# A change to a kernel

A Trainium2 kernel in Tile. Each change is traced through the code before it is run; then its result is given, and at the end why.

## The inputs

From the reference program:

~~~python
D_MODEL = 1024
BATCH = 1
SEQ = 512
DEPTH = 2
GRID_W = 64
CTX_LEN = 256
CHUNK = 64
RMS_EPS = 1e-6
MIX_W = D_MODEL
GLA_W = MIX_W // 4
GLA_HEAD_V = 64
GLA_HEADS = GLA_W // GLA_HEAD_V
GLA_HEAD_K = GLA_HEAD_V // 2
GLA_KDIM = GLA_HEADS * GLA_HEAD_K
GLA_RANK = 16
GLA_GATE_TAU = 16.0
SSD_W = MIX_W // 2
SSD_HEAD_DIM = 64
SSD_HEADS = SSD_W // SSD_HEAD_DIM
SSD_GROUPS = 2
SSD_STATE = 128
SSD_CONV_W = 5
SSD_CONV_CH = SSD_W + 2 * SSD_GROUPS * SSD_STATE
RET_W = MIX_W - GLA_W - SSD_W
RET_HEAD_DIM = 64
RET_HEADS = RET_W // RET_HEAD_DIM
ROPE_BASE = 10000.0
GLA_COLS = 2 * GLA_KDIM + 2 * GLA_W + 2 * GLA_RANK
SSD_COLS = SSD_W + SSD_CONV_CH + 2 * SSD_HEADS
RET_COLS = 4 * RET_W
IN_COLS = GLA_COLS + SSD_COLS + RET_COLS
FFN_HIDDEN = -(-8 * D_MODEL // (3 * 256)) * 256
kernel_name = "hybrid_gla_ssd_retention_dit_block"
_drawn_inputs = setup_inputs
def setup_inputs(seed: int = 0) -> dict:
    key = jax.random.key(seed)
    ks = jax.random.split(key, 24)
    f32 = jnp.float32
    nrm = lambda k, shape, s: jax.random.normal(k, shape, f32) * s
    gain = lambda k, shape: 1.0 + 0.05 * jax.random.normal(k, shape, f32)
    D = D_MODEL
    dt = jnp.exp(jax.random.uniform(ks[17], (DEPTH, 2, SSD_HEADS), f32)
                 * (math.log(0.1) - math.log(0.001)) + math.log(0.001))
    return {
        "x": nrm(ks[0], (BATCH, SEQ, D), 1.0),
        "c": nrm(ks[1], (BATCH, D), 1.0),
        "ctx": nrm(ks[2], (BATCH, CTX_LEN, D), 1.0),
        "c_ctx": nrm(ks[3], (D,), 1.0),
        "ada_w": nrm(ks[4], (DEPTH, D, 6 * D), D ** -0.5),
        "ada_b": nrm(ks[5], (DEPTH, 6 * D), 0.02),
        "norm_mix_pre": gain(ks[6], (DEPTH, D)),
        "norm_mix_post": gain(ks[7], (DEPTH, D)),
        "norm_ffn_pre": gain(ks[8], (DEPTH, D)),
        "norm_ffn_post": gain(ks[9], (DEPTH, D)),
        "w_in": nrm(ks[10], (DEPTH, D, IN_COLS), D ** -0.5),
        "w_out": nrm(ks[11], (DEPTH, MIX_W, D), MIX_W ** -0.5),
        "gla_gate_up": nrm(ks[12], (DEPTH, 2, GLA_RANK, GLA_KDIM), GLA_RANK ** -0.5),
        "gla_gate_b": nrm(ks[13], (DEPTH, 2, GLA_KDIM), 0.1),
        "gla_norm": gain(ks[14], (DEPTH, GLA_W)),
        "ssd_conv_w": nrm(ks[15], (DEPTH, SSD_CONV_W, SSD_CONV_CH), SSD_CONV_W ** -0.5),
        "ssd_conv_b": nrm(ks[16], (DEPTH, SSD_CONV_CH), 0.02),
        "ssd_dt_bias": dt + jnp.log(-jnp.expm1(-dt)),
        "ssd_a_log": jnp.log(jax.random.uniform(ks[18], (DEPTH, 2, SSD_HEADS), f32, 1.0, 16.0)),
        "ssd_d": gain(ks[19], (DEPTH, SSD_HEADS)),
        "ssd_norm": gain(ks[20], (DEPTH, SSD_W)),
        "ret_norm": gain(ks[21], (DEPTH, RET_W)),
        "ffn_w13": nrm(ks[22], (DEPTH, D, 2 * FFN_HIDDEN), D ** -0.5),
        "ffn_w2": nrm(ks[23], (DEPTH, FFN_HIDDEN, D), FFN_HIDDEN ** -0.5),
    }
def setup_inputs(seed=0):
    import zlib
    import numpy as np
    out = dict(_drawn_inputs(seed))
    spreads = {}
    factors = {'gla_gate_b': 2.769,
     'gla_norm': 3.218,
     'ssd_conv_b': 4.548,
     'ssd_d': 8.0,
     'ret_norm': 3.39}
    for name, (base, spread) in spreads.items():
        noise = np.random.default_rng([zlib.crc32(name.encode()), seed]).standard_normal(out[name].shape)
        drawn = base * np.exp(spread * noise) if base else spread * noise
        out[name] = __import__('jax').numpy.asarray(drawn.astype(out[name].dtype))
    for name, factor in factors.items():
        out[name] = (out[name] * factor).astype(out[name].dtype)
    return out
~~~

## The kernel

This version passes the check below. Parts that the changes do not touch are left out, as marked.

~~~python
from contextlib import ExitStack
import numpy as np
import concourse.bacc as bacc
import concourse.bass as bass
import concourse.tile as tile
from concourse import mybir
from concourse._compat import with_exitstack
from concourse.bass_utils import run_bass_kernel_spmd
F32 = mybir.dt.float32
F32R = mybir.dt.float32r
U8 = mybir.dt.uint8
AF = mybir.ActivationFunctionType
ALU = mybir.AluOpType
AX = mybir.AxisListType
PSUM = bass.MemoryType.PSUM
DRAM = bass.MemoryType.DRAM
D = 1024
TL, TC = 512, 256
T = TL + TC
NL = 2
FF = 2816
NF = FF // 128
EPS = 1e-6
LAT = (0, TL)
CTX = (TL, TC)
LEVELS = [64, 32, 16, 8, 4, 2, 1]
C_SSD, C_RET = 800, 2352
def _constants():
# ... lines 29 to 51 left out
    cols = np.tile(np.arange(64), TL // 64).astype(np.float32)
# ... lines 53 to 70 left out
CST, COFF, MSK = _constants()
NC0 = sum(COFF[k][1] for k in ("ident", "sel2"))
@with_exitstack
def tile_backbone(ctx: ExitStack, tc: tile.TileContext, a: dict, out: bass.AP, dbg=None):
    nc = tc.nc
    V, S, G, PE, DMA = nc.vector, nc.scalar, nc.gpsimd, nc.tensor, nc.sync
    dbg = dbg or {}
    pp = ctx.enter_context(tc.tile_pool(name="pp", bufs=1))
    wp = ctx.enter_context(tc.tile_pool(name="wp", bufs=2))
    dp = ctx.enter_context(tc.tile_pool(name="dp", bufs=1, space=DRAM))
    psm = ctx.enter_context(tc.tile_pool(name="psm", bufs=2, space=PSUM))
    psx = ctx.enter_context(tc.tile_pool(name="psx", bufs=5, space=PSUM))
    psa = ctx.enter_context(tc.tile_pool(name="psa", bufs=1, space=PSUM))
    def mm():
        return psm.tile([128, 512], F32, tag="mm", name="mm")
    def px():
        return psx.tile([128, 512], F32, tag="px", name="px")
    def pt(pool, tag, shape, dt=F32, bufs=None):
        kw = {} if bufs is None else {"bufs": bufs}
        return pool.tile(shape, dt, tag=tag, name=tag, **kw)
    def pool(name, bufs=1, side="left"):
        return tc.tile_pool(name=name, bufs=bufs, side=side, reuse_waits="tile")
    st_ = ctx.enter_context(ExitStack())
    sp = st_.enter_context(pool("start", side="right"))
    cst = pt(pp, "cst", [128, CST.shape[1]])
    crow = pt(sp, "crow", [16, 128])
# ... lines 97 to 101 left out
    def C(k, shape=None, **ax):
        o, n = COFF[k]
        v = cst[:, o:o + n]
        return v.rearrange(shape, **ax) if shape else v
# ... lines 106 to 167 left out
    def ada_chunk(ap, l, ch, nraw=2):
        kind, sub = divmod(ch, 4)
        c0 = 256 * ch
        raws = []
        for kq in range(2):
            raw = pt(ap, "araw", [128, 4, 256], bufs=nraw)
            DMA.dma_start(raw, kblk(a["ada_w"][l, 512 * kq:512 * kq + 512, c0:c0 + 256]))
            raws.append(raw)
        ps = psa.tile([128, 512], F32, tag="pa", name="pa") if ap is wp else px()
        for kq in range(2):
            for g in range(4):
                PE.matmul(ps[32 * g:32 * g + 32, 0:256], sil[:, 4 * kq + g, :], raws[kq][:, g, :],
                          start=kq == 0, stop=kq == 1)
        row = pt(ap, "arow", [128, 256], bufs=2)
        S.copy(row, ps[:, 0:256])
        if kind in (2, 5):
            w = 0 if kind == 2 else 1
            PE.matmul(ps[:2, 256:512], sel2, row, start=True, stop=True)
            ab = pt(ap, "arow", [2, 256], bufs=2)
            DMA.dma_start(ab, a["ada_b"][l:l + 1, c0:c0 + 256].to_broadcast([2, 256]))
            V.tensor_tensor(ab, ab, ps[:2, 256:512], ALU.add)
            DMA.dma_start(gts[l, w, :, 256 * sub:256 * sub + 256], ab)
            return
        k = {0: 0, 1: 1, 3: 2, 4: 3}[kind]
        for j in range(2):
            PE.matmul(ps[:, 256 + 2 * j:258 + 2 * j], row[:, 128 * j:128 * j + 128], sel2,
                      start=True, stop=True)
        ks = slice(2 * sub, 2 * sub + 2)
        dst = modc[l][:, k, :, ks]
        bias = cols[l][:, 74 + 8 * k + 2 * sub:76 + 8 * k + 2 * sub].unsqueeze(1).to_broadcast([128, 2, 2])
        V.tensor_tensor(dst, ps[:, 256:260].rearrange("p (j r) -> p r j", r=2), bias, ALU.add)
        if k in (1, 3):
            o = (0 if k == 1 else 8) + 2 * sub
            nw = cols[l][:, o:o + 2]
            V.scalar_tensor_tensor(dst, dst, 1.0, nw.unsqueeze(1).to_broadcast([128, 2, 2]), ALU.add, ALU.mult)
    def kblk(src):
        return src.rearrange("(k p) n -> p k n", p=128)
    def rstd(np_, src, n, scale, eps):
        t = pt(np_, "rs", [128, 4], bufs=6)[:, :n]
        V.tensor_scalar(t, src, scale, eps, ALU.mult, ALU.add)
        G.tensor_tensor(t, t, half[:, :n], ALU.pow)
        return t
    def mean_sq(np_, pieces):
        ss = pt(np_, "ss", [128, 2], bufs=4)
        o = 0
        sq = pt(np_, "y", [128, D])
        for i, pc in enumerate(pieces):
            n = pc.shape[1]
            S.activation(sq[:, o:o + n], pc, AF.Square, scale=1.0 / 32, accum_out=ss[:, i:i + 1])
            o += n
        t = pt(np_, "rs", [128, 4], bufs=6)[:, :1]
        if len(pieces) == 2:
            V.tensor_scalar(t, ss[:, 0:1], ss[:, 1:2], EPS, ALU.add, ALU.add)
        else:
            V.tensor_scalar_add(t, ss[:, 0:1], EPS)
        G.tensor_tensor(t, t, half[:, :1], ALU.pow)
        return t
    def pre_norm(np_, l, k, tb, x):
        r = 0 if tb < 4 else 1
        rs = mean_sq(np_, [x])
        xn = pt(np_, "xn", [128, D])
        V.tensor_scalar_mul(xn, x, rs)
        for j in range(2):
            ps = px()
            h = pt(np_, "hh", [128, 4, 128])
            for q in range(4):
                kb = 4 * j + q
                PE.transpose(ps[:, 128 * q:128 * q + 128], xn[:, 128 * kb:128 * kb + 128], ident)
            for q in range(4):
                kb = 4 * j + q
                V.tensor_scalar(h[:, q], ps[:, 128 * q:128 * q + 128],
                                modc[l][:, k + 1, r, kb:kb + 1], modc[l][:, k, r, kb:kb + 1],
                                ALU.mult, ALU.add)
            sl = (slice(None), slice(4 * j, 4 * j + 4), slice(128 * tb, 128 * tb + 128))
            S.copy(hT[0][sl], h)
            G.tensor_tensor(hT[1][sl], h, hTf[0][sl], ALU.subtract)
    def post_norm(np_, tb, pieces, xin, gw, dst):
        rs = mean_sq(np_, pieces)
        x = pt(np_, "x", [128, D], bufs=2)
        DMA.dma_start(x, xin)
        y = pt(np_, "y", [128, D])
        o = 0
        for pc in pieces:
            n = pc.shape[1]
            V.scalar_tensor_tensor(y[:, o:o + n], pc, rs, gw[:, o:o + n], ALU.mult, ALU.mult)
            o += n
        V.tensor_tensor(x, x, y, ALU.add)
        DMA.dma_start(dst, x)
        return x
    def load_gw(gp, np_, l, w, rs_):
        gw = pt(gp, "gw", [128, 2, D], bufs=1)
        wpt = pt(np_, "xn", [128, D])
        src = a["norm_mix_post"] if w == 0 else a["norm_ffn_post"]
        DMA.dma_start(wpt, src[l:l + 1, :].to_broadcast([128, D]))
        for r in rs_:
            DMA.dma_start(gw[:, r], gts[l, w, r:r + 1, :].to_broadcast([128, D]))
            G.tensor_tensor(gw[:, r], gw[:, r], wpt, ALU.mult)
        return gw
    specs = []
    state = {"next": 0, "units": {}}
    def add(name, shape, srcs, prem=None, hook=None):
        specs.append((name, shape, srcs, prem, hook))
        return len(specs) - 1
    def load(i, hp=None, tag=None):
        name, shape, srcs, prem, hook = specs[i]
        n = int(np.prod(shape[1:]))
        dims = " ".join(f"d{j}" for j in range(len(shape) - 1))
        kw = {f"d{j}": shape[j + 1] for j in range(len(shape) - 1)}
        rs = f"p ({dims}) -> p {dims}"
        hp = hp or wp
        lo = pt(hp, "wlo", [128, 2048], F32R)[:, :n].rearrange(rs, **kw)
        hi = pt(hp, "whi", [128, 2048], F32R)[:, :n].rearrange(rs, **kw)
        raw = pt(wp, "raw", [128, 2048], bufs=1)[:, :n].rearrange(rs, **kw)
        if hook:
            hook(raw)
        for dsl, src in srcs:
            DMA.dma_start(raw[dsl], src)
        if prem is not None:
            for kb in range(shape[1]):
                w = cols[prem][:, 66 + kb:67 + kb]
                S.activation(hi[:, kb], raw[:, kb], AF.Copy, scale=w)
                V.scalar_tensor_tensor(lo[:, kb], raw[:, kb], w, hi.bitcast(F32)[:, kb], ALU.mult, ALU.subtract)
        else:
            S.copy(hi, raw)
            V.tensor_tensor(lo, raw, hi.bitcast(F32), ALU.subtract)
        state["units"][i] = (hi, lo)
    def get(i, ahead=1):
        while state["next"] <= min(i + ahead, len(specs) - 1):
            j = state["next"]
            if specs[j][0] == "wo" and j > i:
                break
            load(j)
            state["next"] += 1
        return state["units"].pop(i)
    allsl = slice(None)
    def w_unit(name, src, c0, n, prem=None):
        return add(name, [128, 8, n], [((allsl,), kblk(src[:, c0:c0 + n]))], prem)
    U = [dict() for _ in range(NL)]
    GROUPS = [2, 4, 4, 4, 4, 4]
    for l in range(NL):
        wi = a["w_in"][l]
        u = U[l]
        u["small"] = add("small", [128, 8, 80],
                         [((allsl, allsl, slice(0, 32)), kblk(wi[:, 768:800])),
                          ((allsl, allsl, slice(64, 80)), kblk(wi[:, 2336:2352]))],
                         hook=lambda raw: G.memset(raw[:, :, 32:64], 0.0))
        u["xbc"] = {j: w_unit("xbc", wi, 1312 + 256 * j, 256) for j in (2, 3, 0, 1)}
        u["z"] = [w_unit("z", wi, 800 + 256 * j, 256) for j in range(2)]
        u["gqk"] = w_unit("gqk", wi, 0, 256)
        u["gv"] = w_unit("gv", wi, 256, 256)
        u["rq"] = w_unit("rq", wi, C_RET, 256)
        u["rk"] = w_unit("rk", wi, C_RET + 256, 256)
        u["rv"] = w_unit("rv", wi, C_RET + 512, 256)
        u["gr"] = w_unit("gr", wi, 512, 256)
        u["rg"] = w_unit("rg", wi, C_RET + 768, 256)
        u["wo"] = [w_unit("wo", a["w_out"][l], 256 * j, 256, l) for j in range(4)]
        u["w13"], u["w2"] = {}, {}
        w13 = a["ffn_w13"][l]
        def add13(f):
            u["w13"][f] = add("w13", [128, 8, 2, 128],
                              [((allsl, allsl, 0), kblk(w13[:, 128 * f:128 * f + 128])),
                               ((allsl, allsl, 1), kblk(w13[:, FF + 128 * f:FF + 128 * f + 128]))])
        f0, nxt = 0, 0
        for gi, gn in enumerate(GROUPS):
            top = min(f0 + gn + (1 if gi + 1 < len(GROUPS) else 0), NF)
            while nxt < top:
                add13(nxt)
                nxt += 1
            u["w2"][gi] = [add("w2", [128, gn, 512],
                               [((allsl,), kblk(a["ffn_w2"][l, 128 * f0:128 * (f0 + gn),
                                                            512 * j:512 * j + 512]))])
                           for j in range(2)]
            f0 += gn
    def gemm3(ps, lhs, rhs, n):
        hi, lo = lhs
        rh, rl = rhs
        for k in range(n):
            for p, (x, y) in enumerate(((hi, rh), (hi, rl), (lo, rh))):
                PE.matmul(ps, x(k), y(k), start=(k == 0 and p == 0), stop=(k == n - 1 and p == 2))
    def gemm_a(unit, csl, m, seg):
        t0, n = seg
        ps = mm()
        w = [(lambda k, t=t: t[:, k][:, csl]) for t in unit]
        h = [(lambda k, t=t: t[:, k, t0:t0 + n]) for t in hT]
        gemm3(ps[:m, :n], w, h, 8)
        return ps
    def gemm_b(ps, unit, tb, nk=8):
        h = [(lambda k, t=t: t[:, k, 128 * tb:128 * tb + 128]) for t in hT]
        w = [(lambda k, t=t: t[:, k]) for t in unit]
        gemm3(ps, h, w, nk)
    def bc(ap, n):
        return ap.unsqueeze(2).to_broadcast([ap.shape[0], ap.shape[1], n])
    with pool("n0") as n0:
        xa = pt(n0, "xa", [128, 6, D])
        xT = pt(n0, "xT", [128, 8, T])
        for tb in range(6):
            src = a["x"][0] if tb < 4 else a["ctx"][0]
            DMA.dma_start(xa[:, tb], src[128 * (tb % 4):128 * (tb % 4) + 128, :])
        for tb in range(6):
            x = xa[:, tb]
            rs = mean_sq(n0, [x])
            V.tensor_scalar_mul(x, x, rs)
            for j in range(2):
                ps = px()
                for q in range(4):
                    PE.transpose(ps[:, 128 * q:128 * q + 128], x[:, 512 * j + 128 * q:512 * j + 128 * q + 128],
                                 ident)
                dst = xT[:, 4 * j:4 * j + 4, 128 * tb:128 * tb + 128]
                (S.copy if j == 0 else V.tensor_copy)(dst, ps.rearrange("p (k f) -> p k f", f=128))
        for i in range(4):
            ada_chunk(n0, 0, i, 8)
            ada_chunk(n0, 0, 4 + i, 8)
            for kb in (2 * i, 2 * i + 1):
                for r, (t0, n) in enumerate((LAT, CTX)):
                    V.tensor_scalar(xT[:, kb, t0:t0 + n], xT[:, kb, t0:t0 + n], modc[0][:, 1, r, kb:kb + 1],
                                    modc[0][:, 0, r, kb:kb + 1], ALU.mult, ALU.add)
                S.copy(hT[0][:, kb], xT[:, kb])
                (G if kb % 2 else V).tensor_tensor(hT[1][:, kb], xT[:, kb], hTf[0][:, kb], ALU.subtract)
    load_params(1)
    mskf = pt(sp, "mskf", list(MSK.shape))
    DMA.dma_start(mskf, a["msk"])
    G.tensor_copy(msk, mskf)
    st_.close()
    for l in range(NL):
        last = l == NL - 1
        u = U[l]
        cl = cols[l]
        segs_all = [LAT, CTX]
        segs_out = [LAT] if last else [LAT, CTX]
        tbs_all = [4, 5, 0, 1, 2, 3]
        tbs_out = [0, 1, 2, 3] if last else tbs_all
        mx = ctx.enter_context(ExitStack())
        Ms = mx.enter_context(pool(f"Ms{l}", side="right"))
        gx = ctx.enter_context(ExitStack())
        M = gx.enter_context(pool(f"M{l}", side="right"))
        gqk = pt(M, "gqk", [128, 2, T])
        GG = pt(M, "GG", [128, 2, T])
        def proj_b(nm, tbs, evac):
            un = get(u[nm])
            for tb in tbs:
                ps = mm()
                gemm_b(ps[:, :256], un, tb)
                evac(tb, ps[:, :256])
        with pool(f"Z{l}", side="right") as Zp, pool(f"S{l}") as Sp:
            z = pt(Zp, "z", [128, 6, 512])
            CB = pt(Sp, "CB", [128, 4, T])
            xs = pt(Sp, "xs", [128, 6, 512])
            dtc = pt(Sp, "dtc", [128, 6, 16])
            gcol = pt(Sp, "gcol", [128, 6, 16])
            eG = pt(Sp, "eG", [128, 6, 16])
            decx = pt(Sp, "decx", [128, 6, 16])
            wcol = pt(Sp, "wcol", [128, 6, 16])
            with pool(f"Sa{l}") as Sa:
                un = get(u["small"])
                lr = pt(Sa, "lr", [32, T])
                dtx = pt(Sa, "dtx", [80, T])
                dte = pt(Sa, "dte", [80, T])
                R = slice(64, 80)
                gup = pt(Sa, "gup", [32, 2, 128])
                G.memset(gup, 0.0)
                for d in range(2):
                    DMA.dma_start(gup[16 * d:16 * d + 16, d], a["gla_gate_up"][l, d])
                for t0, n in segs_all:
                    ps = gemm_a(un, slice(0, 80), 80, (t0, n))
                    S.copy(lr[:, t0:t0 + n], ps[0:32, :n])
                    S.activation(dtx[R, t0:t0 + n], ps[R, :n], AF.Identity, bias=dtb[l][R, 0:1])
                    S.activation(dte[R, t0:t0 + n], ps[R, :n], AF.Abs, bias=dtb[l][R, 0:1])
                S.activation(dte[R], dte[R], AF.Exp, scale=-1.0)
                dtu = pt(Sa, "dtu", [80, T])
                V.tensor_scalar_add(dtu[R], dte[R], 1.0)
                gz = []
                for d in range(2):
                    zz = pt(Sa, f"gz{d}", [128, T])
                    ee = pt(Sa, f"ge{d}", [128, T])
                    for t0, n in segs_all:
                        ps = px()
                        PE.matmul(ps[:, :n], gup[:, d], lr[:, t0:t0 + n], start=True, stop=True)
                        S.activation(zz[:, t0:t0 + n], ps[:, :n], AF.Identity, bias=cl[:, 64 + d:65 + d])
                        S.activation(ee[:, t0:t0 + n], ps[:, :n], AF.Abs, bias=cl[:, 64 + d:65 + d])
                    S.activation(ee, ee, AF.Exp, scale=-1.0)
                    gz.append((zz, ee))
                dtl = pt(Sa, "dtl", [80, T])
                tc.keep_in_program_order(S.activation(dtl[R], dtu[R], AF.Ln))
                for d in range(2):
                    zz, ee = gz[d]
                    tc.keep_in_program_order(S.activation(ee, ee, AF.Ln, bias=1.0))
                    V.scalar_tensor_tensor(zz, zz, 0.0, ee, ALU.min, ALU.subtract)
                V.scalar_tensor_tensor(dtu[R], dtu[R], -1.0, dte[R], ALU.add, ALU.subtract)
                V.tensor_tensor(dtl[R], dtl[R], dtu[R], ALU.subtract)
                V.scalar_tensor_tensor(dtl[R], dtx[R], 0.0, dtl[R], ALU.max, ALU.add)
                V.tensor_scalar_mul(dtx[R], dtl[R], dtb[l][R, 1:2])
                for tb in range(6):
                    s_ = slice(128 * tb, 128 * tb + 128)
                    V.tensor_tensor_scan(dte[R, s_], ones[R], dtx[R, s_], 0.0, ALU.mult, ALU.add)
                    V.tensor_tensor_scan(dtu[R, s_][:, ::-1], ones[R], dtx[R, s_][:, ::-1], 0.0,
                                         ALU.mult, ALU.add)
                    V.tensor_tensor_scan(GG[:, 0, s_], ones, gz[0][0][:, s_], 0.0, ALU.mult, ALU.add)
                    V.tensor_tensor_scan(GG[:, 1, s_][:, ::-1], ones, gz[1][0][:, s_][:, ::-1], 0.0,
                                         ALU.mult, ALU.add)
                DMA.dma_start(gds[l][0:8, :], dte[64:72, :])
                DMA.dma_start(gds[l][8:16, :], dtu[72:80, :])
                pc, pg = px(), px()
                for tb in range(6):
                    s_ = slice(128 * tb, 128 * tb + 128)
                    for q, srct in enumerate((dtl, dte, dtu)):
                        o = 48 * tb + 16 * q
                        PE.transpose(pc[:, o:o + 16], srct[R, s_], ident[R, 64:80])
                rh = pt(Sa, "rh", [80, 2, 6, 16])
                idb = ident[R, 64:80].unsqueeze(1).to_broadcast([16, 6, 16])
                V.tensor_tensor(rh[R, 0], idb, dte[R].rearrange("p (b t) -> p b t", t=128)[:, :, 127:128]
                                .to_broadcast([16, 6, 16]), ALU.mult)
                V.tensor_tensor(rh[R, 1], idb, dtu[R].rearrange("p (b t) -> p b t", t=128)[:, :, 0:1]
                                .to_broadcast([16, 6, 16]), ALU.mult)
                PE.matmul(pg[:, :192], ones[R], rh[R].rearrange("p a b c -> p (a b c)"),
                          start=True, stop=True)
                pcv = pc[:, :288].rearrange("p (b q r) -> p b q r", q=3, r=16)
                pgv = pg[:, :192].rearrange("p (q b r) -> p q b r", q=2, r=16)
                V.tensor_copy(dtc, pcv[:, :, 0])
                for d in range(2):
                    r_ = slice(8 * d, 8 * d + 8)
                    V.tensor_copy(gcol[:, :, r_], pcv[:, :, 1 + d, r_])
                    V.tensor_copy(decx[:, :, r_], pgv[:, d, :, r_])
                V.tensor_tensor(wcol, decx, gcol, ALU.subtract)
                S.activation(wcol, wcol, AF.Exp)
                V.tensor_tensor(wcol, wcol, dtc, ALU.mult)
                S.activation(eG, gcol, AF.Exp)
                S.activation(decx, decx, AF.Exp)
            with pool(f"Sc{l}") as Sa:
                xpb = [pt(Sa, f"xp{j}", [128, T + 8]) for j in range(2)]
                for xp in xpb:
                    G.memset(xp[:, 0:2], 0.0)
                    G.memset(xp[:, 514:518], 0.0)
                    G.memset(xp[:, 774:776], 0.0)
                for fb in (4, 5, 6, 7, 0, 1, 2, 3):
                    if fb % 2 == 0:
                        un = get(u["xbc"][fb // 2])
                    segs = segs_out if fb >= 6 else segs_all
                    w = 772 if CTX in segs else 512
                    xp = xpb[fb % 2]
                    for t0, n in segs:
                        ps = gemm_a(un, slice(128 * (fb % 2), 128 * (fb % 2) + 128), 128, (t0, n))
                        o = 2 if t0 == 0 else 518
                        S.copy(xp[:, o:o + n], ps[:, :n])
                    acc = pt(Sa, "acc", [128, T + 4], bufs=2)
                    cw = lambda k: cl[:, 16 + 8 * k + fb:17 + 8 * k + fb]
                    V.tensor_scalar(acc[:, :w], xp[:, 0:w], cw(0), cl[:, 56 + fb:57 + fb], ALU.mult, ALU.add)
                    for k in range(1, 5):
                        V.scalar_tensor_tensor(acc[:, :w], xp[:, k:k + w], cw(k), acc[:, :w],
                                               ALU.mult, ALU.add)
                    th = pt(Sa, "th", [128, T + 4], bufs=2)
                    S.activation(th[:, :w], acc[:, :w], AF.Tanh)
                    dst = CB[:, fb - 4] if fb >= 4 else pt(Sa, "xf", [128, T], bufs=2)
                    for t0, n in segs:
                        o = 0 if t0 == 0 else 516
                        V.scalar_tensor_tensor(dst[:, t0:t0 + n], th[:, o:o + n], 1.0, acc[:, o:o + n],
                                               ALU.add, ALU.mult)
                    if fb < 4:
                        ps = [px(), px()]
                        for tb in range(6):
                            PE.transpose(ps[tb // 4][:, 128 * (tb % 4):128 * (tb % 4) + 128],
                                         dst[:, 128 * tb:128 * tb + 128], ident)
                        fs = slice(128 * fb, 128 * fb + 128)
                        S.copy(xs[:, 0:4, fs], ps[0].rearrange("p (b f) -> p b f", f=128))
                        S.copy(xs[:, 4:6, fs], ps[1][:, :256].rearrange("p (b f) -> p b f", f=128))
            for j in range(2):
                un = get(u["z"][j])
                for tb in tbs_out:
                    ps = mm()
                    gemm_b(ps[:, :256], un, tb)
                    S.copy(z[:, tb, 256 * j:256 * j + 256], ps[:, :256])
            with pool(f"Sb{l}") as Sb, tc.high_priority(offset=330):
                def ssd_state(tb, d, cur):
                    pst, pstb = px(), px()
                    for g in range(2):
                        PE.transpose(pstb[:, 128 * g:128 * g + 128], CB[:, g, 128 * tb:128 * tb + 128], ident)
                    bt = pt(Sb, "bt", [128, 256], bufs=2)
                    S.copy(bt, pstb[:, :256])
                    xw = pt(Sb, "xw", [128, 512], bufs=2)
                    G.tensor_tensor(xw.rearrange("p (h e) -> p h e", h=8),
                                    xs[:, tb].rearrange("p (h e) -> p h e", h=8),
                                    bc(wcol[:, tb, 8 * d:8 * d + 8], 64), ALU.mult)
                    for g in range(2):
                        PE.matmul(pst[:, 256 * g:256 * g + 256], bt[:, 128 * g:128 * g + 128],
                                  xw[:, 256 * g:256 * g + 256], start=True, stop=True)
                    nst = pt(Sb, "sst" if d == 0 else "sbt", [128, 512], bufs=2 if d == 0 else 4)
                    if cur is None:
                        S.copy(nst, pst)
                    else:
                        G.tensor_tensor(nst.rearrange("p (h e) -> p h e", h=8),
                                        cur.rearrange("p (h e) -> p h e", h=8),
                                        bc(decx[:, tb, 8 * d:8 * d + 8], 64), ALU.mult)
                        V.tensor_tensor(nst, nst, pst, ALU.add)
                    return nst
                def ssd_out(tb, Sf, Sbw):
                    tsl = slice(128 * tb, 128 * tb + 128)
                    cb = px()
                    for g in range(2):
                        PE.matmul(cb[:, 128 * g:128 * g + 128], CB[:, g, tsl], CB[:, 2 + g, tsl], start=True, stop=True)
                    yi = px()
                    for g in range(2):
                        Rt = pt(Sb, "Rt", [128, 2, 4, 128], bufs=2)
                        for d in range(2):
                            DMA.dma_start(Rt[:, d], gds[l][8 * d + 4 * g:8 * d + 4 * g + 4, tsl]
                                          .unsqueeze(0).to_broadcast([128, 4, 128]))
                        cbm = pt(Sb, "cbm", [128, 2, 128], bufs=2)
                        V.tensor_tensor(cbm, cb[:, 128 * g:128 * g + 128].unsqueeze(1).to_broadcast([128, 2, 128]),
                                        tri, ALU.mult)
                        W = pt(Sb, "W", [128, 4, 128], bufs=2)
                        E = pt(Sb, "E", [128, 4, 128], bufs=2)
                        for h in range(4):
                            hh = 4 * g + h
                            V.tensor_scalar(E[:, h], Rt[:, 1, h], gcol[:, tb, 8 + hh:9 + hh], None,
                                            ALU.subtract)
                            V.scalar_tensor_tensor(E[:, h], Rt[:, 0, h], gcol[:, tb, hh:hh + 1],
                                                   E[:, h], ALU.subtract, ALU.min)
                        S.activation(E, E, AF.Exp)
                        for h in range(4):
                            hh = 4 * g + h
                            V.tensor_scalar_mul(W[:, h], cbm[:, 1], dtc[:, tb, 8 + hh:9 + hh])
                            V.scalar_tensor_tensor(W[:, h], cbm[:, 0], dtc[:, tb, hh:hh + 1],
                                                   W[:, h], ALU.mult, ALU.add)
                        G.tensor_tensor(W, W, E, ALU.mult)
                        for h in range(4):
                            hh = 4 * g + h
                            PE.matmul(yi[:, 64 * hh:64 * hh + 64], W[:, h],
                                      xs[:, tb, 64 * hh:64 * hh + 64], start=True, stop=True)
                    y = pt(Sb, "y", [128, 512], bufs=2)
                    yv = y.rearrange("p (h e) -> p h e", h=8)
                    G.tensor_tensor(yv, xs[:, tb].rearrange("p (h e) -> p h e", h=8),
                                    bc(dsk[l], 64), ALU.mult)
                    V.tensor_tensor(y, y, yi, ALU.add)
                    if Sf is not None or Sbw is not None:
                        for d, st in enumerate((Sf, Sbw)):
                            if st is None:
                                continue
                            yx = px()
                            for g in range(2):
                                PE.matmul(yx[:, 256 * g:256 * g + 256], CB[:, 2 + g, tsl],
                                          st[:, 256 * g:256 * g + 256], start=True, stop=True)
                            y1 = pt(Sb, "y1", [128, 512], bufs=2)
                            V.tensor_tensor(y1.rearrange("p (h e) -> p h e", h=8),
                                            yx.rearrange("p (h e) -> p h e", h=8),
                                            bc(eG[:, tb, 8 * d:8 * d + 8], 64), ALU.mult)
                            G.tensor_tensor(y, y, y1, ALU.add)
                    tz = pt(Sb, "y1", [128, 512], bufs=2)
                    S.activation(tz, z[:, tb], AF.Tanh, scale=0.5)
                    V.scalar_tensor_tensor(tz, tz, 1.0, z[:, tb], ALU.add, ALU.mult)
                    V.tensor_tensor(z[:, tb], y, tz, ALU.mult)
                    ss = pt(Sb, "ss", [128, 1], bufs=4)
                    S.activation(tz, z[:, tb], AF.Square, accum_out=ss)
                    rs = rstd(Sb, ss, 1, 1.0 / 512, 4 * EPS)
                    V.tensor_scalar_mul(z[:, tb], z[:, tb], rs)
                    DMA.dma_start(yds[l][tsl, :], z[:, tb])
                todo = [(l, ch) for ch in range(8, 24)]
                if not last:
                    todo += [(l + 1, ch) for ch in range(8)]
                def ada_some(ad, n):
                    for _ in range(min(n, len(todo))):
                        ada_chunk(ad, *todo.pop(0))
                sf = sb = None
                for tbs in ([4, 5], [0, 1, 2, 3]):
                    need = tbs[0] in tbs_out
                    ent = {}
                    for tb in tbs[::-1]:
                        ent[tb] = sb
                        if tb != 0:
                            sb = ssd_state(tb, 1, sb)
                    for tb in tbs:
                        if need:
                            ssd_out(tb, sf, ent[tb])
                        if tb != 3:
                            sf = ssd_state(tb, 0, sf)
            un = get(u["gqk"])
            for j in range(2):
                for t0, n in (segs_out if j == 0 else segs_all):
                    ps = gemm_a(un, slice(128 * j, 128 * j + 128), 128, (t0, n))
                    if j == 0:
                        S.mul(gqk[:, j, t0:t0 + n], ps[:, :n], 32.0 ** -0.5)
                    else:
                        S.copy(gqk[:, j, t0:t0 + n], ps[:, :n])
            def to_dram(dr, c0):
                def evac(tb, ps):
                    sg = pt(Ms, "stg", [128, 256], bufs=3)
                    S.copy(sg, ps)
                    DMA.dma_start(dr[128 * tb:128 * tb + 128, c0:c0 + 256], sg)
                return evac
            proj_b("gv", tbs_all, to_dram(vds[l], 0))
            proj_b("rq", tbs_out, to_dram(qds[l], 0))
            ada_some(wp, 3)
            proj_b("rk", tbs_all, to_dram(qds[l], 256))
            ada_some(wp, 3)
            proj_b("rv", tbs_all, to_dram(vds[l], 256))
        rx = ctx.enter_context(ExitStack())
        M2 = rx.enter_context(pool(f"M2{l}"))
        vvg = pt(M2, "vvg", [128, 6, 512])
        qst = ctx.enter_context(ExitStack())
        Q = qst.enter_context(pool(f"Q{l}"))
        qk = pt(Q, "qk", [128, 6, 512])
        tok = lambda dr: dr.rearrange("(b p) n -> p b n", p=128)
        DMA.dma_start(vvg[:, :, 0:256], tok(vds[l])[:, :, 0:256])
        if last:
            DMA.dma_start(qk[:, 0:4], tok(qds[l])[:, 0:4])
            DMA.dma_start(qk[:, 4:6, 256:512], tok(qds[l])[:, 4:6, 256:512])
        else:
            DMA.dma_start(qk, tok(qds[l]))
        DMA.dma_start(vvg[:, :, 256:512], tok(vds[l])[:, :, 256:512])
        Rp = qst.enter_context(pool(f"R{l}"))
        def rope(tb):
            for j in range(2):
                v = qk[:, tb, 256 * j:256 * j + 256].rearrange("p (h a f) -> p h a f", h=4, a=2)
                t = pt(Rp, "rope", [128, 2, 4, 2, 32], bufs=1)
                for q, cs in enumerate((cosc, sinc)):
                    G.tensor_tensor(t[:, q], v, cs[:, tb].unsqueeze(1).unsqueeze(1)
                                    .to_broadcast([128, 4, 2, 32]), ALU.mult)
                V.tensor_tensor(v[:, :, 0], t[:, 0, :, 0], t[:, 1, :, 1], ALU.subtract)
                V.tensor_tensor(v[:, :, 1], t[:, 0, :, 1], t[:, 1, :, 0], ALU.add)
        def head_norm(Pl, y, dst):
            yv = y.rearrange("p (h e) -> p h e", h=4)
            sq = pt(Pl, "hsq", [128, 256], bufs=1)
            G.tensor_tensor(sq, y, y, ALU.mult)
            ss = pt(Pl, "hss", [128, 4], bufs=4)
            V.tensor_reduce(ss, sq.rearrange("p (h e) -> p h e", h=4), AX.X, ALU.add)
            rs = rstd(Pl, ss, 4, 4.0 / 64, 4 * EPS)
            V.tensor_tensor(dst.rearrange("p (h e) -> p h e", h=4), yv, bc(rs, 64), ALU.mult)
        def ret_state(tb, d, cur):
            kw = pt(Rp, "rkw", [128, 256], bufs=2)
            G.tensor_tensor(kw.rearrange("p (h e) -> p h e", h=4),
                            qk[:, tb, 256:512].rearrange("p (h e) -> p h e", h=4),
                            bc(kgf if d == 0 else kgb, 64), ALU.mult)
            ps = px()
            for pr in range(2):
                PE.matmul(ps[:, 128 * pr:128 * pr + 128], kw[:, 128 * pr:128 * pr + 128],
                          vvg[:, tb, 256 + 128 * pr:384 + 128 * pr], start=True, stop=True)
            nst = pt(Rp, f"rs{d}", [128, 2, 128], bufs=2 if d == 0 else 4)
            V.tensor_tensor(nst, ps[:, :256].rearrange("p (r f) -> p r f", r=2),
                            C("bdr").unsqueeze(1).to_broadcast([128, 2, 128]), ALU.mult)
            if cur is not None:
                for pr in range(2):
                    V.scalar_tensor_tensor(nst[:, pr], cur[:, pr], rdec[:, pr:pr + 1], nst[:, pr],
                                           ALU.mult, ALU.add)
            return nst
        def ret_out(tb, sf, sb):
# ... lines 710 to 720 left out
            A = pt(Rp, "rA", [128, 4, 128], bufs=2)
# ... lines 722 to 772 left out
        def pump(n=1):
            for _ in range(n):
                next(ret, None)
        with pool(f"G{l}") as Gp:
            sf = sb = None
            for (t0, n), tbs in ((CTX, [4, 5]), (LAT, [0, 1, 2, 3])):
# ... lines 779 to 805 left out
                if need:
                    A = pt(Gp, "A", [128, 4, TL], bufs=1)
                    for li, s in enumerate(LEVELS):
                        XX = pt(Gp, "XX", [128, 2, TL], bufs=2)[:, :, :n]
# ... lines 810 to 847 left out
                def gla_state(i, tb, d, cur):
                    ps = px()
                    PE.matmul(ps[:, :256], kwt[d][:, 128 * i:128 * i + 128], vvg[:, tb, 0:256],
                              start=True, stop=True)
                    nst = pt(Gp, f"gs{d}", [128, 256], bufs=2 if d == 0 else 4)
                    V.tensor_tensor(nst, ps[:, :256], C("bdg"), ALU.mult)
                    if cur is not None:
                        V.scalar_tensor_tensor(nst, cur, dec[d][:, i:i + 1], nst, ALU.mult, ALU.add)
                    return nst
# ... lines 857 to 888 left out
        gx.close()
        wop = rx.enter_context(pool(f"wo{l}", bufs=2, side="right"))
        qst.close()
        nps = rx.enter_context(pool(f"nw{l}", bufs=2))
        wos = []
        def load_wo():
            j = len(wos)
            load(u["wo"][j], hp=None if j < 2 else wop)
            state["next"] = u["wo"][j] + 1
            wos.append(state["units"].pop(u["wo"][j]))
# ... lines 899 to 901 left out
        def front_load(tb):
            tsl = slice(128 * tb, 128 * tb + 128)
            gt = pt(nps, "gt", [128, 512])
            ys = pt(nps, "ys", [128, 512])
            DMA.dma_start(gt, rds[l][tsl, :])
            DMA.dma_start(ys, yds[l][tsl, :])
            fr[tb] = gt, ys
# ... lines 909 to 940 left out
        def out_back(tb, po):
            tsl = slice(128 * tb, 128 * tb + 128)
            if l == 0:
                src = (a["x"][0] if tb < 4 else a["ctx"][0])[128 * (tb % 4):128 * (tb % 4) + 128, :]
            else:
                src = xsd[tsl, :]
            x = post_norm(nps, tb, po, src, gw[:, 0 if tb < 4 else 1], xsd[tsl, :])
            pre_norm(nps, l, 2, tb, x)
        prev = None
        for tb in tbs_out:
# ... lines 951 to 957 left out
        ada_some(wp, len(todo))
        with pool(f"F{l}") as F:
            acc = pt(F, "facc", [128, 6, D])
            hid = {}
            def ffn_up(f):
# ... lines 963 to 980 left out
            def ffn_down(gi, f0, gn, tb, un, j):
                ps = px()
                lh = [(lambda k, q=q: hid[f0 + k][q][:, 128 * tb:128 * tb + 128]) for q in range(2)]
                rh = [(lambda k, t=t: t[:, k]) for t in un]
                gemm3(ps, lh, rh, gn)
                ac = acc[:, tb, 512 * j:512 * j + 512]
                if gi == 0:
                    S.copy(ac, ps)
                else:
                    V.tensor_tensor(ac, ac, ps, ALU.add)
            f0, nxt = 0, 0
            for gi, gn in enumerate(GROUPS):
# ... lines 993 to 1002 left out
                else:
                    un = [get(u["w2"][gi][0], 1), get(u["w2"][gi][1], 0)]
                    with pool(f"nf{l}", 2) as nf:
                        gw = load_gw(F, nf, l, 1, [0] if last else [0, 1])
                        def ffn_back(tb):
                            tsl = slice(128 * tb, 128 * tb + 128)
                            dst = out[0, tsl, :] if last else xsd[tsl, :]
                            x = post_norm(nf, tb, [acc[:, tb]], xsd[tsl, :], gw[:, 0 if tb < 4 else 1], dst)
                            if not last:
                                pre_norm(nf, l + 1, 0, tb, x)
# ... lines 1013 to 1021 left out
NAMES = ["x", "c", "ctx", "c_ctx", "ada_w", "ada_b", "norm_mix_pre", "norm_mix_post", "norm_ffn_pre",
         "norm_ffn_post", "w_in", "w_out", "gla_gate_up", "gla_gate_b", "gla_norm", "ssd_conv_w",
         "ssd_conv_b", "ssd_dt_bias", "ssd_a_log", "ssd_d", "ssd_norm", "ret_norm", "ffn_w13", "ffn_w2"]
def kernel(**inputs):
# ... lines 1026 to 1029 left out
    aps = {k: nc.dram_tensor(f"{k}_dram", list(v.shape), mybir.dt.from_np(v.dtype),
                             kind="ExternalInput").ap() for k, v in arrays.items()}
    out = nc.dram_tensor("out_0_dram", [1, TL, D], F32, kind="ExternalOutput").ap()
    with tile.TileContext(nc, schedule_with_timeline_sim=True) as tc:
        tile_backbone(tc, aps, out)
    nc.finalize() if not nc.is_finalized() else None
# ... lines 1036 to 1038 left out
~~~

## The check

Each version is built for the chip and then run in the instruction-level simulator with its race detector on. The run must end, and the outputs must be finite and agree with the reference within bounds. A version can fail by a data race, a semaphore race, a deadlock, NaN or inf, wrong values, a read of memory that it has not written, or a refusal by the build. The simulator fills memory that was never written with NaN and refuses most reads of bytes that still belong to an earlier tile. Tile gives a tile its slot at its first write; tiles of one tag take their slots in the order in which the code first writes them, while other ready work may be reordered; a deadlock over slots is found when the kernel is built.

## Change 1, to the kernel above

~~~diff
--- before.py
+++ after.py
@@ -360,10 +360,10 @@
     with pool("n0") as n0:
         xa = pt(n0, "xa", [128, 6, D])
         xT = pt(n0, "xT", [128, 8, T])
-        for tb in range(6):
+        def x_load(tb):
             src = a["x"][0] if tb < 4 else a["ctx"][0]
             DMA.dma_start(xa[:, tb], src[128 * (tb % 4):128 * (tb % 4) + 128, :])
-        for tb in range(6):
+        def x_in(tb):
             x = xa[:, tb]
             rs = mean_sq(n0, [x])
             V.tensor_scalar_mul(x, x, rs)
@@ -374,7 +374,11 @@
                                  ident)
                 dst = xT[:, 4 * j:4 * j + 4, 128 * tb:128 * tb + 128]
                 (S.copy if j == 0 else V.tensor_copy)(dst, ps.rearrange("p (k f) -> p k f", f=128))
+        for tb in range(6):
+            x_load(tb)
         for i in range(4):
+            for tb in ((0, 1, 2), (3, 4, 5), (), ())[i]:
+                x_in(tb)
             ada_chunk(n0, 0, i, 8)
             ada_chunk(n0, 0, 4 + i, 8)
             for kb in (2 * i, 2 * i + 1):
@@ -408,8 +412,8 @@
                 ps = mm()
                 gemm_b(ps[:, :256], un, tb)
                 evac(tb, ps[:, :256])
-        with pool(f"Z{l}", side="right") as Zp, pool(f"S{l}") as Sp:
-            z = pt(Zp, "z", [128, 6, 512])
+        with ExitStack() as sx:
+            Sp = sx.enter_context(pool(f"S{l}"))
             CB = pt(Sp, "CB", [128, 4, T])
             xs = pt(Sp, "xs", [128, 6, 512])
             dtc = pt(Sp, "dtc", [128, 6, 16])
@@ -417,6 +421,8 @@
             eG = pt(Sp, "eG", [128, 6, 16])
             decx = pt(Sp, "decx", [128, 6, 16])
             wcol = pt(Sp, "wcol", [128, 6, 16])
+            scx = sx.enter_context(ExitStack())
+            Sc = scx.enter_context(pool(f"Sc{l}"))
             with pool(f"Sa{l}") as Sa:
                 un = get(u["small"])
                 lr = pt(Sa, "lr", [32, T])
@@ -492,8 +498,8 @@
                 V.tensor_tensor(wcol, wcol, dtc, ALU.mult)
                 S.activation(eG, gcol, AF.Exp)
                 S.activation(decx, decx, AF.Exp)
-            with pool(f"Sc{l}") as Sa:
-                xpb = [pt(Sa, f"xp{j}", [128, T + 8]) for j in range(2)]
+            with scx:
+                xpb = [pt(Sc, f"xp{j}", [128, T + 8]) for j in range(2)]
                 for xp in xpb:
                     G.memset(xp[:, 0:2], 0.0)
                     G.memset(xp[:, 514:518], 0.0)
@@ -508,15 +514,15 @@
                         ps = gemm_a(un, slice(128 * (fb % 2), 128 * (fb % 2) + 128), 128, (t0, n))
                         o = 2 if t0 == 0 else 518
                         S.copy(xp[:, o:o + n], ps[:, :n])
-                    acc = pt(Sa, "acc", [128, T + 4], bufs=2)
+                    acc = pt(Sc, "acc", [128, T + 4], bufs=2)
                     cw = lambda k: cl[:, 16 + 8 * k + fb:17 + 8 * k + fb]
                     V.tensor_scalar(acc[:, :w], xp[:, 0:w], cw(0), cl[:, 56 + fb:57 + fb], ALU.mult, ALU.add)
                     for k in range(1, 5):
                         V.scalar_tensor_tensor(acc[:, :w], xp[:, k:k + w], cw(k), acc[:, :w],
                                                ALU.mult, ALU.add)
-                    th = pt(Sa, "th", [128, T + 4], bufs=2)
+                    th = pt(Sc, "th", [128, T + 4], bufs=2)
                     S.activation(th[:, :w], acc[:, :w], AF.Tanh)
-                    dst = CB[:, fb - 4] if fb >= 4 else pt(Sa, "xf", [128, T], bufs=2)
+                    dst = CB[:, fb - 4] if fb >= 4 else pt(Sc, "xf", [128, T], bufs=2)
                     for t0, n in segs:
                         o = 0 if t0 == 0 else 516
                         V.scalar_tensor_tensor(dst[:, t0:t0 + n], th[:, o:o + n], 1.0, acc[:, o:o + n],
@@ -529,6 +535,8 @@
                         fs = slice(128 * fb, 128 * fb + 128)
                         S.copy(xs[:, 0:4, fs], ps[0].rearrange("p (b f) -> p b f", f=128))
                         S.copy(xs[:, 4:6, fs], ps[1][:, :256].rearrange("p (b f) -> p b f", f=128))
+            Zp = sx.enter_context(pool(f"Z{l}", side="right"))
+            z = pt(Zp, "z", [128, 6, 512])
             for j in range(2):
                 un = get(u["z"][j])
                 for tb in tbs_out:
~~~

### Trace

1. Diff inventory, in order.
 - Hunk 1: the load loop becomes `x_load(tb)`, and the norm/transpose loop becomes `x_in(tb)`. Touches `xa`, `xT`, tags `ss`, `y`, `rs`, `px`.
 - Hunk 2: all six `x_load` calls run first. Inside `for i in range(4)`, `x_in` runs for 0,1,2 at i=0, for 3,4,5 at i=1, and for none later.
 - Hunk 3: pool Z and tile `z` leave the head of the SSD block; `sx` is an ExitStack that opens pool S.
 - Hunk 4: `scx` opens pool Sc before pool Sa.
 - Hunks 5 to 7: `with scx:` replaces the old Sc block; `xp0`, `xp1`, `acc`, `th`, `xf` come from `Sc`.
 - Hunk 8: pool Z and `z` open after the convolution loop, before the `u["z"]` projection.

2. `x_load` facts. Six DMAs write `xa[:, 0]` to `xa[:, 5]`, all issued in program order before any `x_in`. `x_in(tb)` reads `xa[:, tb]`, whose writer comes earlier in the program, so Tile puts the wait there. Names resolve: `x`, `rs`, `ps`, `dst` are locals of the function, and `ident` and `mean_sq` are outer names. This part closes.

3. What `x_in` writes. For j=0 and j=1, `dst = xT[:, 4 * j:4 * j + 4, 128 * tb:128 * tb + 128]`. One call thus fills all eight kb rows, but only 128 token columns. By hand:
 - tb 0: columns 0:128 of kb 0..7.
 - tb 2: columns 256:384.
 - tb 3: 384:512; tb 4: 512:640; tb 5: 640:768.
 After the three calls at i=0, `xT[:, :, 0:384]` is written and `xT[:, :, 384:768]` is not.

4. Question: does the modulation at i=0 stay within 0:384? The loop is `for kb in (2 * i, 2 * i + 1)`, giving kb 0 and 1, and `for r, (t0, n) in enumerate((LAT, CTX))`. LAT is (0, 512) and CTX is (512, 256).
 - kb 0, r 0: `V.tensor_scalar(xT[:, kb, t0:t0 + n], xT[:, kb, t0:t0 + n], ...)` reads `xT[:, 0, 0:512]`. Columns 384:512 have no writer yet.
 - kb 0, r 1: reads `xT[:, 0, 512:768]`, none of which has been written.
 - kb 1 repeats both.
 The split calls follow tokens, while the modulation follows feature blocks across all tokens. The two axes do not match.

5. Question: could scheduling run the later `x_in(3)` before this read? The two ada chunks between them touch `modc`, not `xT`. In program order the tensor_scalar on kb 0 reads and writes `xT[:, 0, 384:512]`, and `x_in(3)` writes it afterwards. Tile tracks WAR and WAW dependencies from tile history, so the S.copy of `x_in(3)`, j=0, must follow that tensor_scalar. No schedule places the producer first.

6. Question: can an earlier tile have given those bytes finite values? `xT` belongs to pool n0, a left-side pool entered at the start; the printed earlier SBUF pools are pp, wp and the right-side `start`, all still open here. `xT` has one buffer and is requested once. The affected columns therefore hold no data of this tile, and any leftover bytes from an unseen earlier pool would belong to another tile. Either way the read is bad.

7. Following the bytes. `S.copy(hT[0][:, kb], xT[:, kb])` copies all 768 columns for kb 0 and 1, and the subtraction fills `hT[1]` likewise. NaN input would give NaN in `hT[0][:, 0:2, 384:768]`. At i=1, `x_in(3..5)` rewrites `xT` for kb 0 and 1, but hT for those blocks is not recomputed. All six tokens blocks are complete for kb 2,3 at i=1 and for kb 4 to 7 at i=2 and 3. So exactly kb 0 and 1 are bad, and layer 0's first projection reads them.

8. PSUM at the interleave. `x_in` takes two `px` slots of five and `ada_chunk(n0, ...)` one, each evacuated in the same call with nothing held across. No slot cycle appears here. `araw` has 8 buffers and each chunk takes two, each read by its own matmuls, so it closes too.

9. Pool order in the SSD block. Left-side nesting is S, Sc, Sa: Sa closes at the end of its `with`, then `with scx:` closes Sc, then Sb opens. The second close of `scx` by `sx` finds an empty stack. `xp0` and `xp1` are cleared at their three pads before reads, as before; `acc`, `th` and `xf` are written before use. On the right, Z opens above M and closes with `sx`, before `gx` closes M. Its first write is `S.copy(z[:, tb, ...])`, and `ssd_out` reads only blocks in `tbs_out`, which that loop wrote.

10. Space. Sc's tiles hold 2·3104 + 2·3088 + 2·3088 + 2·3072 = 24,704 bytes before padding. Sa holds five [*, 768] tiles at 15,360, `gup` 1,024, gz/ge 12,288 and `rh` 768, in all 29,440. Together that is 54,144 with z absent. The Sb phase holds z at 12,288 plus Sb tags: bt 2,048, xw 4,096, sst 4,096, sbt 8,192, Rt 8,192, cbm 2,048, W, E, y and y1 at 4,096 each, which is 45,056 before the small tags. That is 57,344, already needed by the passing code beside the same S, M and Ms. The new peak stays below it.

11. Omitted lines include `load_params`, the `hT` set-up and the constants. None lies between the printed i=0 calls, so they cannot supply the missing columns.

12. Weighing. The SSD pool moves hold up. The one fault is certain on every schedule: at i=0, kb=0, the VectorE modulation reads `xT[:, 0, 384:512]` and then `xT[:, 0, 512:768]` before any instruction has written them. NaN spreading through `hT` is its consequence, so the forecast is an unwritten read met first, with NaN as the other label the same event might carry.

Verdict before the run: it reads memory that it has not written, or goes out of bounds (chance of passing: 2 in 100).

### Result

The version read memory that it had not written, or went out of bounds.

~~~text
RuntimeError: Attempt to read data for sbuf tensor xT_135 (id: 20) accessed memory that's partially uninitialized
~~~

## Trying a fix

Step 4 of the trace found this fault: `xT_135` in the message is the tile `xT`, "partially uninitialized" because `x_in` has filled only token columns 0:384 when the modulation of kb 0 and 1 at i=0 reads it. The message prints no column range.

~~~diff
--- before.py
+++ after.py
@@ -382,5 +382,5 @@
             ada_chunk(n0, 0, i, 8)
             ada_chunk(n0, 0, 4 + i, 8)
-            for kb in (2 * i, 2 * i + 1):
+            for kb in ((), (0, 1, 2, 3), (4, 5), (6, 7))[i]:
                 for r, (t0, n) in enumerate((LAT, CTX)):
                     V.tensor_scalar(xT[:, kb, t0:t0 + n], xT[:, kb, t0:t0 + n], modc[0][:, 1, r, kb:kb + 1],
~~~

The first modulation now follows all six `x_in` calls, so `xT` is complete. By i=1, chunks 0, 1, 4 and 5 have written `modc` for kb 0 to 3; later blocks keep their places, and each kb runs once. No tile or slot is added. The remaining risk is a hidden fault in the pool moves, where the largest listed total stays at 57,344 bytes; their nesting closes in order, so passing is likely. Chance of passing: 88 in 100.

The patched version passed the check.

The pass bears out the order fault in `xT`, and the pool moves pass in the same run; no run tested those hunks alone, and the patched version was not run on a chip. The patch cures the fault. It gives up the place of kb 0 and 1's modulation at i=0, but keeps the split of `x_in` around the first two chunks. Putting all six `x_in` calls at i=0 would also mend it, at the cost of that split.

## Why change 1 failed

The rule, which the simulator enforces and the code decides, is that every byte a VectorE `tensor_scalar` reads must already be written. Before the change, a separate loop ran the norm and transposes of all six token blocks ahead of the first modulation.

A chip would be harmed (not run): stale bytes would enter `hT` for kb 0 and 1, columns 384:768, which are not recomputed before layer 0's mixer projections read them.

The trace in hindsight. Steps 3 and 4 decided it; steps 5 and 6 closed the two ways out, a later writer moved ahead and bytes left by an earlier tile.

Step 1 is false in its numbering. It says "Hunks 5 to 7" and "Hunk 8", but the diff has seven hunks: `with scx:` and the `Sc` tiles are hunks 5 and 6, and the late Z pool is hunk 7. Step 5 is false where it puts two ada chunks between the read and `x_in(3)`: both chunks of i=0 stand before the modulation, the next two come after `x_in(5)`, and no chunk lies between. Its conclusion rests on the later write of the same bytes and holds. The byte sums of step 10, before padding, recount correctly: 24,704, 29,440, 54,144, 45,056 and 57,344.

The first result already settles space, since that version built and reached the simulator. The patched version keeps the pool moves of step 9 and passes, and no second fault showed.

To carry over. When a producer loop is split and interleaved with its consumer, compare the axis each covers: here each producer call fills a token range, while each consumer trip reads all tokens of two feature blocks, so every producer call must come first.
